# A change to a kernel

A Trainium2 kernel in Tile. Each change is traced through the code before it is run; then its result is given, and at the end why.

## The inputs

From the reference program:

~~~python
D_MODEL = 2048
BATCH = 1
SEQ = 256
DEPTH = 1
HEAD_DIM = 128
N_HEADS_DIFF = 6
N_HEADS_MOBA = 4
N_HEADS_DIL = 6
N_SELF_HEADS = N_HEADS_DIFF + N_HEADS_MOBA + N_HEADS_DIL
W_DIFF = N_HEADS_DIFF * HEAD_DIM
W_MOBA = N_HEADS_MOBA * HEAD_DIM
W_DIL = N_HEADS_DIL * HEAD_DIM
MIX_WIDTH = W_DIFF + W_MOBA + W_DIL
DIFF_QK_DIM = HEAD_DIM // 2
Q_BLOCK = 128
MOBA_BLOCK = 256
MOBA_TOPK = 3
MOBA_Q_CHUNK = 64
DIL_PAIRS = ((128, 1), (512, 4), (2048, 16))
DIL_BLOCK = 128
N_BUCKETS = 32
REL_MAX_DIST = 2048
N_MEM = 256
N_MEM_HEADS = 4
MEM_WIDTH = N_MEM_HEADS * HEAD_DIM
D_FF = 5632
CONV_WIDTH = 3
NORM_EPS = 1e-6
NEG_INF = -1e30
kernel_name = 'hybrid_diff_moba_dilated_trunk'
_drawn_inputs = setup_inputs
def setup_inputs(seed: int = 0) -> dict:
    key = jax.random.key(seed)
    ks = jax.random.split(key, 19)
    f32 = jnp.float32
    def w(k, shape, fan_in):
        return jax.random.normal(k, shape, f32) * fan_in ** -0.5
    def gain(k, shape):
        return 1.0 + 0.02 * jax.random.normal(k, shape, f32)
    return {
        'x': jax.random.normal(ks[0], (BATCH, SEQ, D_MODEL), f32),
        'mem': jax.random.normal(ks[1], (BATCH, N_MEM, D_MODEL), f32),
        'w_in': w(ks[2], (DEPTH, D_MODEL, 3 * MIX_WIDTH), D_MODEL),
        'w_out': w(ks[3], (DEPTH, MIX_WIDTH, D_MODEL), MIX_WIDTH),
        'g_mix': gain(ks[4], (DEPTH, D_MODEL)),
        'diff_lambda': 0.1 * jax.random.normal(ks[5], (DEPTH, 4, DIFF_QK_DIM), f32),
        'diff_subln': gain(ks[6], (DEPTH, HEAD_DIM)),
        'rel_bias_table': 0.3 * jax.random.normal(ks[7], (N_BUCKETS, N_SELF_HEADS), f32),
        'g_cross': gain(ks[8], (DEPTH, D_MODEL)),
        'g_mem': gain(ks[9], (DEPTH, D_MODEL)),
        'w_cq': w(ks[10], (DEPTH, D_MODEL, MEM_WIDTH), D_MODEL),
        'w_ckv': w(ks[11], (DEPTH, D_MODEL, 2 * MEM_WIDTH), D_MODEL),
        'w_co': w(ks[12], (DEPTH, MEM_WIDTH, D_MODEL), MEM_WIDTH),
        'g_ffn': gain(ks[13], (DEPTH, D_MODEL)),
        'w_up': w(ks[14], (DEPTH, D_MODEL, 2 * D_FF), D_MODEL),
        'conv_w': w(ks[15], (DEPTH, CONV_WIDTH, D_FF), CONV_WIDTH),
        'conv_b': 0.01 * jax.random.normal(ks[16], (DEPTH, D_FF), f32),
        'w_down': w(ks[17], (DEPTH, D_FF, D_MODEL), D_FF),
        'g_final': gain(ks[18], (D_MODEL,)),
    }
def setup_inputs(seed=0):
    import zlib
    import numpy as np
    out = dict(_drawn_inputs(seed))
    spreads = {}
    factors = {'g_mix': 3.32,
     'diff_subln': 5.417,
     'g_cross': 8.0,
     'g_mem': 8.0,
     'g_ffn': 4.043,
     'conv_b': 28.277,
     'g_final': 8.083}
    for name, (base, spread) in spreads.items():
        noise = np.random.default_rng([zlib.crc32(name.encode()), seed]).standard_normal(out[name].shape)
        drawn = base * np.exp(spread * noise) if base else spread * noise
        out[name] = __import__('jax').numpy.asarray(drawn.astype(out[name].dtype))
    for name, factor in factors.items():
        out[name] = (out[name] * factor).astype(out[name].dtype)
    return out
~~~

## The kernel

This version passes the check below. Parts that the changes do not touch are left out, as marked.

~~~python
import math
from contextlib import ExitStack
import numpy as np
import concourse.bass as bass
import concourse.tile as tile
from concourse import mybir
from concourse.masks import make_identity
from concourse._compat import with_exitstack
F32 = mybir.dt.float32
F32R = mybir.dt.float32r
AF = mybir.ActivationFunctionType
ALU = mybir.AluOpType
AX = mybir.AxisListType
P = 128
D = 2048
S = 256
NT = 2
KD = D // P
HA, HB, HC = 6, 4, 6
NH = HA + HB + HC
DFF = 5632
KF = DFF // P
CW = 3
NMH = 4
MW = NMH * P
NBUCK = 32
EPS = 1e-6
NEG = -1.0e30
LAM_INIT = 0.8 - 0.6 * math.exp(-0.3 * 0)
HALF = 1024
NRAW = 3
# ... lines 32 to 34 left out
MIX, MEM, CROSS, FFN = range(4)
BUCKET_AT = list(range(17)) + [22, 30, 40, 54, 73, 99, 134, 182, 246]
RL = 384
def bias_constants():
# ... lines 39 to 42 left out
    add = np.full((NH, RL), NEG, np.float32)
# ... lines 44 to 49 left out
def trunk(ctx, tc, x, mem, w_in, w_out, g_mix, diff_lambda, diff_subln, rel_bias_table, g_cross, g_mem,
          w_cq, w_ckv, w_co, g_ffn, w_up, conv_w, conv_b, w_down, g_final, onehot, biasadd, out):
    nc = tc.nc
    PE, DVE, ACT, POOL, SP = nc.tensor, nc.vector, nc.scalar, nc.gpsimd, nc.sync
    PSUM = bass.MemoryType.PSUM
    cst = ctx.enter_context(tc.tile_pool(name="cst", bufs=1))
    wpool = ctx.enter_context(tc.tile_pool(name="wpool", bufs=1))
    tmp = ctx.enter_context(tc.tile_pool(name="tmp", bufs=1))
    buf0 = ctx.enter_context(tc.tile_pool(name="buf0", bufs=1))
# ... lines 59 to 61 left out
    buf1 = att_ctx.enter_context(tc.tile_pool(name="buf1", bufs=1))
    head_ctx = ExitStack()
    pools = {"att": head_ctx.enter_context(tc.tile_pool(name="heads", bufs=1)), "nqk": 16, "nv": 2}
    ctx.enter_context(tc.manual_schedule())
    def acc_tile():
        return psum.tile([P, 512], F32, tag="acc", name="acc", bufs=NACC)
    def at_tile():
        return psum.tile([P, 512], F32, tag="at", name="at", bufs=8 - NACC)
    turn = [0]
    def any_tile():
        turn[0] += 1
        return (acc_tile if turn[0] % 8 < NACC else at_tile)()
# ... lines 74 to 81 stand in the diff
    def wsrc(w, row0, nk, col0, ncol):
        pitch = w.shape[-1]
        return bass.AP(tensor=w.tensor, offset=w.offset + row0 * pitch + col0,
                       ap=[[pitch, P], [P * pitch, nk], [1, ncol]])
    def load(p, parts=1):
        p.raw = wpool.tile([P, 2 * HALF], F32, tag="raw", name="raw", bufs=NRAW)
        at = 0
        for src in p.srcs:
            n = 1
            for _, c in src.ap[1:]:
                n *= c
            dst = p.raw[:, at:at + n]
            if len(src.ap) == 3:
                dst = dst.rearrange("p (k n) -> p k n", k=src.ap[1][1])
            if parts == 1:
                SP.dma_start(dst, src)
            else:
                m = src.ap[1][1] // 2
                for h in range(2):
                    half = bass.AP(tensor=src.tensor, offset=src.offset + h * m * src.ap[1][0],
                                   ap=[list(src.ap[0]), [src.ap[1][0], m], list(src.ap[2])])
# ... lines 103 to 118 stand in the diff
    POOL.memset(mhalf, -0.5)
    gT = cst.tile([P, 4, KD], F32, name="gT")
    def rstd_of(ss, n, width, r=None):
        ms = small(width, f"ms{width}")
        DVE.tensor_scalar(ms, ss, 1.0 / n, EPS, op0=ALU.mult, op1=ALU.add)
        if r is None:
# ... lines 125 to 159 stand in the diff
        def mm(pi):
            def f(p, h):
                hi, lo = (a.rearrange("p (k n) -> p k n", k=2) for a in p.parts[h])
                for n in range(4):
                    if pi == 0 and h == 0:
                        accs[n] = bank()
                    for j in range(2):
                        k = 4 * pi + 2 * h + j
                        xk = src()[:, k, :]
                        PE.matmul(accs[n], hi[:, j, n * P:(n + 1) * P], xk, start=(k == 0), stop=False)
                        PE.matmul(accs[n][:, :S], lo[:, j, n * P:(n + 1) * P], xk[:, :S], start=False,
                                  stop=(k == rows - 1))
                    if pi == rows // 4 - 1 and h == 1:
                        evac(n, accs[n])
            return f
        for pi in range(rows // 4):
            pieces.append(Piece([wsrc(w, pi * 512, 4, col0, 512)], mm(pi)))
    def astat_chunk(w, col0, ncol, src, evac, korder):
# ... lines 178 to 180 left out
        last = len(korder) // nk - 1
        def mm(pi):
            def f(p, h):
                hi, lo = (a.rearrange("p (k n) -> p k n", k=nkh) for a in p.parts[h])
                for t in range(NT):
                    if pi == 0 and h == 0:
                        accs[t] = acc_tile()
                    o = accs[t][:, :ncol]
                    for j in range(nkh):
                        i = nk * pi + nkh * h + j
                        k = korder[i]
                        xh = src()[:, k, t * P:(t + 1) * P]
                        xl = src()[:, k, S + t * P:S + (t + 1) * P]
                        PE.matmul(o, xh, hi[:, j, :], start=(i == 0), stop=False)
                        PE.matmul(o, xh, lo[:, j, :], start=False, stop=False)
                        PE.matmul(o, xl, hi[:, j, :], start=False, stop=(i == len(korder) - 1))
                    if pi == last and h == 1:
                        evac(t, o)
            return f
        for pi in range(last + 1):
            ks = korder[pi * nk:(pi + 1) * nk]
            srcs, at = [], 0
            while at < nk:
# ... lines 204 to 206 left out
                srcs.append(wsrc(w, ks[at] * P, n, col0, ncol))
                at += n
            pieces.append(Piece(srcs, mm(pi)))
    def merge(a):
        t = tmp.tile([P, S], F32, tag="mg", name="mg", bufs=4)
# ... lines 212 to 376 stand in the diff
            ncol = min(512, nheads * P - done)
            key = (tag, done // 512)
            def evac(t, o, key=key, ncol=ncol):
                if t == 0:
                    vN[key] = pools["att"].tile([P, NT, 512], F32, tag="v", name="v", bufs=pools["nv"])
# ... lines 382 to 391 stand in the diff
    group(C0, HC, HA + HB, "C", P ** -0.5)
# ... lines 393 to 413 stand in the diff
        def evac(t, o):
            xc = xbig[:, t, c * 512:(c + 1) * 512]
            DVE.tensor_tensor(xc, o, xc, op=ALU.add)
            square_sum(xc, ss[:, 4 * t + c:4 * t + c + 1])
        return evac
    korder = list(range(HA)) + list(range(HA + HB, NH)) + list(range(HA, HA + HB))
    astat_chunk(w_out, 0, 512, lambda: mixed["t"], add_out(0, ss1), korder)
    memdone = now()
    for c in range(1, 4):
        astat_chunk(w_out, c * 512, 512, lambda: mixed["t"], add_out(c, ss1), korder)
    ssm = small(8, "ssm", 1)
    memx = {}
    def load_mem(i):
# ... lines 427 to 539 stand in the diff
        o = outs[t, 2 * h + n]
        wh, wl = hi[:, n * 512:(n + 1) * 512], lo[:, n * 512:(n + 1) * 512]
        PE.matmul(o, ah, wh, start=(k == 0), stop=False)
        PE.matmul(o, ah, wl, start=False, stop=False)
        PE.matmul(o, al, wh, start=False, stop=(k == KF - 1))
    ss3 = small(8, "ss3", 1)
    fin = {}
    def down(k):
        def f(p, h):
            if k == 0 and h == 0:
                for t in range(NT):
                    for n in range(4):
                        outs[t, n] = any_tile()
            fin[k] = p
            if k < KF - TAIL:
                for t in range(NT):
                    for n in range(2):
                        down_mm(p, k, h, t, n)
            elif k == KF - 1 and h == 1:
                for t in range(NT):
                    for n in range(4):
                        for kk in range(KF - TAIL, KF):
                            down_mm(fin[kk], kk, n // 2, t, n % 2)
                        xc = xbig[:, t, n * 512:(n + 1) * 512]
                        DVE.tensor_tensor(xc, outs[t, n], xc, op=ALU.add)
                        square_sum(xc, ss3[:, 4 * t + n:4 * t + n + 1])
                        DVE.tensor_tensor(xc, xc, gfin["t"][:, n * 512:(n + 1) * 512], op=ALU.mult)
                    tot = small(1, "tot3", 2)
                    DVE.reduce_sum(tot, ss3[:, 4 * t:4 * t + 4], axis=AX.X)
                    r = rstd_of(tot, D, 1)
                    for n in range(4):
                        xc = xbig[:, t, n * 512:(n + 1) * 512]
                        if n % 2:
                            ACT.activation(xc, xc, AF.Copy, scale=r)
                        else:
                            DVE.tensor_scalar_mul(xc, xc, r)
                        SP.dma_start(out[t * P:(t + 1) * P, n * 512:(n + 1) * 512], xc)
# ... lines 577 to 588 stand in the diff
    nload = 0
    xv = x.rearrange("(t p) d -> p t d", p=P)
    for c in range(4):
        SP.dma_start(xbig[:, :, c * 512:(c + 1) * 512], xv[:, :, c * 512:(c + 1) * 512])
        if nload < NRAW:
            load(pieces[nload], 1 if nload else 2)
# ... lines 595 to 603 stand in the diff
    subg = cst.tile([P, 1], F32, name="subg")
    POOL.dma_start(subg, bass.AP(tensor=diff_subln.tensor, offset=diff_subln.offset, ap=[[1, P], [1, 1]]))
    cw = pools["att"].tile([P, NT, 512], F32, tag="v", name="v", bufs=pools["nv"])[:KF, 0, :].rearrange("p (j n) -> p j n", j=CW + 1)
    POOL.dma_start(cw[:, :CW, :], conv_w.rearrange("j (n p) -> n j p", p=P))
    POOL.dma_start(cw[:, CW, :], conv_b.rearrange("(n p) -> n p", p=P))
    convT = cst.tile([P, KF, CW + 1], F32, name="convT")
    pg = at_tile()
    PE.transpose(pg[:, :4 * KD], g4, ident[:4 * KD, :4 * KD])
# ... lines 612 to 630 stand in the diff
        e = small(2, "lamsum", 1)
        for i in range(2):
            j = tmp.tile([P, 64], F32, tag="lj", name="lj", bufs=1)
            DVE.tensor_tensor_reduce(out=j, in0=lp[:, 2 * i, :], in1=lp[:, 2 * i + 1, :], scale=1.0, scalar=0.0,
                                     op0=ALU.mult, op1=ALU.add, accum_out=e[:, i:i + 1])
        ACT.activation(e, e, AF.Exp)
        DVE.tensor_tensor(lam, e[:, 0:1], e[:, 1:2], op=ALU.subtract)
# ... lines 638 to 663 stand in the diff
         "w_co", "g_ffn", "w_up", "conv_w", "conv_b", "w_down"}
def kernel(**inputs):
    import concourse.bacc as bacc
    from concourse.bass_utils import run_bass_kernel_spmd
# ... lines 668 to 674 left out
    onehot, add = bias_constants()
    arrays["in_onehot"], arrays["in_biasadd"] = onehot, add
    for name, a in arrays.items():
        args.append(nc.dram_tensor(name, a.shape, mybir.dt.from_np(a.dtype), kind="ExternalInput").ap())
    args.append(nc.dram_tensor("out_0", (S, D), F32, kind="ExternalOutput").ap())
# ... lines 680 to 683 left out
~~~

## The check

Each version is built for the chip and then run in the instruction-level simulator with its race detector on. The run must end, and the outputs must be finite and agree with the reference within bounds. A version can fail by a data race, a semaphore race, a deadlock, NaN or inf, wrong values, a read of memory that it has not written, or a refusal by the build. The simulator fills memory that was never written with NaN and refuses most reads of bytes that still belong to an earlier tile. Tile gives a tile its slot at its first write; tiles of one tag take their slots in the order in which the code first writes them, while other ready work may be reordered; a deadlock over slots is found when the kernel is built.

## Change 1, to the kernel above

~~~diff
--- before.py
+++ after.py
@@ -74,8 +74,8 @@
     def small(n, name, bufs=4):
         return tmp.tile([P, n], F32, tag=f"sm_{name}", name=name, bufs=bufs)
     class Piece:
-        def __init__(self, srcs, mm, split=None):
-            self.srcs, self.mm, self.split = srcs, mm, split
+        def __init__(self, srcs, mm, extra=None):
+            self.srcs, self.mm, self.extra = srcs, mm, extra
             self.raw = None
             self.parts = [None, None]
     pieces = []
@@ -103,16 +103,26 @@
                     SP.dma_start(dst[:, h * m:(h + 1) * m, :], half)
             at += n
         assert at == 2 * HALF
-    def split(p, h):
-        if p.split is not None:
-            p.split(p, h)
-            return
-        src = p.raw[:, h * HALF:(h + 1) * HALF]
+    def split_hi(p, h):
         hi = wpool.tile([P, HALF], F32R, tag="hi", name="hi", bufs=NSPLIT)
         lo = wpool.tile([P, HALF], F32R, tag="lo", name="lo", bufs=NSPLIT)
-        ACT.copy(hi, src)
-        DVE.tensor_tensor(lo, src, hi.bitcast(F32), op=ALU.subtract)
+        ACT.copy(hi, p.raw[:, h * HALF:(h + 1) * HALF])
         p.parts[h] = (hi, lo)
+        if p.extra is not None and h == 0:
+            p.extra[0]()
+    def split_lo(p, h):
+        hi, lo = p.parts[h]
+        DVE.tensor_tensor(lo, p.raw[:, h * HALF:(h + 1) * HALF], hi.bitcast(F32), op=ALU.subtract)
+        if p.extra is not None and h == 0:
+            p.extra[1]()
+    pre, post = {}, {}
+    def before(i, f):
+        pre.setdefault(i, []).append(f)
+    def after(i, f):
+        post.setdefault(i, []).append(f)
+    def now():
+        return 2 * len(pieces)
+    cur = [0]
     ident = cst.tile([P, P], F32, name="ident")
     make_identity(nc, ident)
     mhalf = cst.tile([P, 1], F32, name="mhalf")
@@ -125,35 +135,52 @@
             r = small(width, f"rstd{width}")
         POOL.tensor_tensor(r, ms, mhalf.to_broadcast([P, width]) if width > 1 else mhalf, op=ALU.pow)
         return r
-    def put(src, g, dst, t, c):
-        p = at_tile()
-        for j in range(4):
-            PE.transpose(p[:, j * P:(j + 1) * P], src[:, j * P:(j + 1) * P], ident)
-        xg = tmp.tile([P, 4, P], F32, tag="xg", name="xg", bufs=3)
-        gain = gT[:, g, 4 * c:4 * c + 4]
-        DVE.tensor_tensor(xg, p.rearrange("p (k n) -> p k n", k=4), gain[:, :, None].to_broadcast([P, 4, P]),
-                          op=ALU.mult)
-        hi = dst[:, 4 * c:4 * c + 4, t * P:(t + 1) * P]
-        lo = dst[:, 4 * c:4 * c + 4, S + t * P:S + (t + 1) * P]
-        ACT.copy(hi, xg)
-        DVE.tensor_tensor(lo, xg, hi.bitcast(F32), op=ALU.subtract)
+    def put_steps(src, g, dst, t, c):
+        st = {}
+        def turn():
+            st["p"] = at_tile()
+            for j in range(4):
+                PE.transpose(st["p"][:, j * P:(j + 1) * P], src()[:, j * P:(j + 1) * P], ident)
+        def gain():
+            st["x"] = tmp.tile([P, 4, P], F32, tag="xg", name="xg", bufs=3)
+            gk = gT[:, g, 4 * c:4 * c + 4]
+            DVE.tensor_tensor(st["x"], st["p"].rearrange("p (k n) -> p k n", k=4),
+                              gk[:, :, None].to_broadcast([P, 4, P]), op=ALU.mult)
+        def high():
+            st["hi"] = dst()[:, 4 * c:4 * c + 4, t * P:(t + 1) * P]
+            ACT.copy(st["hi"], st["x"])
+        def low():
+            lo = dst()[:, 4 * c:4 * c + 4, S + t * P:S + (t + 1) * P]
+            DVE.tensor_tensor(lo, st["x"], st["hi"].bitcast(F32), op=ALU.subtract)
+        return turn, gain, high, low
+    def put(i, src, g, dst, t, c):
+        turn, gain, high, low = put_steps(src, g, dst, t, c)
+        after(i, turn)
+        before(i + 1, gain)
+        after(i + 1, high)
+        before(i + 2, low)
     rcol, rrow = {}, {}
-    def norm_factors(key, ss):
-        tot = small(2, "tot")
-        DVE.reduce_sum(tot, ss.rearrange("p (t c) -> p t c", t=2), axis=AX.X)
-        rcol[key] = tmp.tile([P, 2], F32, name=f"rcol_{key}")
-        rstd_of(tot, D, 2, rcol[key])
-        if key == "last":
-            return
-        p = at_tile()
-        for t in range(NT):
-            PE.matmul(p[:, t * P:(t + 1) * P], rcol[key][:, t:t + 1].to_broadcast([P, P]), ident, start=True,
-                      stop=True)
-        rrow[key] = tmp.tile([P, S], F32, tag="rrow", name="rrow", bufs=2)
-        ACT.copy(rrow[key], p[:, :S])
-    def square_sum(src, acc):
+    def norm_factors(i, key, ss):
+        st = {}
+        def column():
+            tot = small(2, "tot")
+            DVE.reduce_sum(tot, ss.rearrange("p (t c) -> p t c", t=2), axis=AX.X)
+            rcol[key] = tmp.tile([P, 2], F32, name=f"rcol_{key}")
+            rstd_of(tot, D, 2, rcol[key])
+        def turn():
+            st["p"] = at_tile()
+            for t in range(NT):
+                PE.matmul(st["p"][:, t * P:(t + 1) * P], rcol[key][:, t:t + 1].to_broadcast([P, P]), ident,
+                          start=True, stop=True)
+        def row():
+            rrow[key] = tmp.tile([P, S], F32, tag="rrow", name="rrow", bufs=2)
+            ACT.copy(rrow[key], st["p"][:, :S])
+        before(i, column)
+        after(i + 1, turn)
+        after(i + 2, row)
+    def square_sum(src, acc, n=512):
         junk = tmp.tile([P, 512], mybir.dt.bfloat16, tag="junk", name="junk", bufs=2)
-        ACT.activation(junk, src, AF.Square, accum_out=acc)
+        ACT.activation(junk[:, :n], src, AF.Square, accum_out=acc)
     def wstat_chunk(w, col0, ncol, src, evac, rows=KD, bank=acc_tile):
         accs = [None] * 4
         assert ncol == 512
@@ -212,165 +239,197 @@
         ACT.copy(t, a[:, S:])
         DVE.tensor_tensor(t, a[:, :S], t, op=ALU.add)
         return t
-    def merge_to(dst, a, scale, row):
-        DVE.scalar_tensor_tensor(dst, merge(a), scale, row, op0=ALU.mult, op1=ALU.mult)
+    def merge_to(n, place, a, scale, key):
+        m = merge(a)
+        before(cur[0] + 1 + n // 2, lambda: DVE.scalar_tensor_tensor(place(), m, scale, rrow[key], op0=ALU.mult,
+                                                                     op1=ALU.mult))
     qT, kT, vN = {}, {}, {}
+    hT = {}
     mixed = {}
     cross = {}
     lam = small(1, "lam", 1)
     bias_dram = dram.tile([NH, P, RL], F32, name="bias_dram")
-    BT, ST = {}, {}
+    BT = {}
     def load_bias(h):
-        BT[h] = pools["att"].tile([P, S], F32, tag="bias", name="bias", bufs=4)
+        BT[h] = pools["att"].tile([P, S], F32, tag="bias", name="bias", bufs=5)
         src = bass.AP(tensor=bias_dram.tensor, offset=bias_dram.offset + h * P * RL + 127,
                       ap=[[RL - 1, P], [1, S]])
         SP.dma_start(BT[h], src)
-    def store_mixed(h, dst, o, scale=None):
-        hi, lo = dst[:, h, :S], dst[:, h, S:]
-        if scale is None:
-            ACT.activation(hi, o, AF.Copy)
-            DVE.tensor_tensor(lo, o, hi.bitcast(F32), op=ALU.subtract)
-        else:
-            ACT.activation(hi, o, AF.Copy, scale=scale)
-            DVE.scalar_tensor_tensor(lo, o, scale, hi.bitcast(F32), op0=ALU.mult, op1=ALU.subtract)
+    def store_high(h, dst, o, scale=1.0):
+        ACT.activation(dst[:, h, :S], o, AF.Copy, scale=scale)
+    def store_low(h, dst, o, scale=1.0):
+        DVE.scalar_tensor_tensor(dst[:, h, S:], o, scale, dst[:, h, :S].bitcast(F32), op0=ALU.mult,
+                                 op1=ALU.subtract)
+    SEG = (slice(0, P), slice(P, 3 * P))
     def scores(q, k, lo=0, hi=P):
         sp = at_tile()
-        PE.matmul(sp[:, :P], q[lo:hi, :P], k[lo:hi, :P], start=True, stop=True)
-        PE.matmul(sp[:, P:3 * P], q[lo:hi, P:], k[lo:hi, :], start=True, stop=True)
+        PE.matmul(sp[:, SEG[0]], q[lo:hi, :P], k[lo:hi, :P], start=True, stop=True)
+        PE.matmul(sp[:, SEG[1]], q[lo:hi, P:], k[lo:hi, :], start=True, stop=True)
         return sp
-    def exps(sp, b, m, l, o):
-        s = pools["att"].tile([P, RL], F32, tag="s", name="s", bufs=4)
-        DVE.tensor_tensor_reduce(out=s[:, :P], in0=sp[:, :P], in1=b[:, P:], scale=1.0, scalar=-3.0e38,
-                                 op0=ALU.add, op1=ALU.max, accum_out=m[:, o:o + 1])
-        DVE.tensor_tensor_reduce(out=s[:, P:3 * P], in0=sp[:, P:3 * P], in1=b, scale=1.0, scalar=-3.0e38,
-                                 op0=ALU.add, op1=ALU.max, accum_out=m[:, o + 1:o + 2])
-        nm = small(2, "nm")
-        DVE.tensor_scalar_mul(nm, m[:, o:o + 2], -1.0)
-        for t, sl in enumerate((slice(0, P), slice(P, 3 * P))):
-            ACT.activation(s[:, sl], s[:, sl], AF.Exp, bias=nm[:, t:t + 1], accum_out=l[:, o + t:o + t + 1])
+    def biased(sp, b, nm):
+        s = pools["att"].tile([P, RL], F32, tag="s", name="s", bufs=3)
+        m = small(2, "m")
+        for t, bt in enumerate((b[:, P:], b)):
+            DVE.tensor_tensor_reduce(out=s[:, SEG[t]], in0=sp[:, SEG[t]], in1=bt, scale=1.0, scalar=-3.0e38,
+                                     op0=ALU.add, op1=ALU.max, accum_out=m[:, t:t + 1])
+        DVE.tensor_scalar_mul(nm, m, -1.0)
         return s
+    def exps(s, nm, l):
+        for t in range(2):
+            ACT.activation(s[:, SEG[t]], s[:, SEG[t]], AF.Exp, bias=nm[:, t:t + 1], accum_out=l[:, t:t + 1])
     def transposed(s):
         pt = at_tile()
         for j in range(3):
             PE.transpose(pt[:, j * P:(j + 1) * P], s[:, j * P:(j + 1) * P], ident)
-        t = pools["att"].tile([P, RL], F32, tag="pt", name="pt", bufs=2)
+        return pt
+    def copied(pt):
+        t = pools["att"].tile([P, RL], F32, tag="pt", name="pt", bufs=4)
         ACT.copy(t, pt[:, :3 * P])
         return t
-    SEG = (slice(0, P), slice(P, 3 * P))
-    def plain_head(h, v, vcol):
-        def s1():
-            ST[h] = scores(qT[h], kT[h])
-            m, l = small(2, "m2"), small(2, "l2")
-            s = exps(ST[h], BT[h], m, l, 0)
+    def set_in(st, key, f):
+        st[key] = f()
+    def plain_head(i, h, v, vcol, ipv=0):
+        st = {}
+        def softmax():
+            st["nm"], st["l"] = small(2, "nm"), small(2, "l2")
+            st["s"] = biased(st["sp"], BT[h], st["nm"])
+        def normal():
             r = small(2, "r2")
-            DVE.reciprocal(r, l)
-            for t in range(2):
-                DVE.tensor_scalar_mul(s[:, SEG[t]], s[:, SEG[t]], r[:, t:t + 1])
-            ST[h] = s
-        def s2():
-            ST[h] = transposed(ST[h])
-        def s3():
-            pt, vv = ST.pop(h), vN[v]
-            o = at_tile()
+            DVE.reciprocal(r, st["l"])
+            for t in range(2):
+                DVE.tensor_scalar_mul(st["s"][:, SEG[t]], st["s"][:, SEG[t]], r[:, t:t + 1])
+        def pv():
+            pt, vv = st["pt"], vN[v]
+            st["o"] = o = at_tile()
             c = slice(vcol * P, (vcol + 1) * P)
             PE.matmul(o[:, :S], vv[:, 0, c], pt[:, :S], start=True, stop=False)
             PE.matmul(o[:, P:S], vv[:, 1, c], pt[:, S:3 * P], start=False, stop=True)
-            store_mixed(h, mixed["t"], o[:, :S])
-        return [s1, s2, s3]
-    def diff_head(h, v, vcol):
-        def s1():
-            sp = [scores(qT[h], kT[h], 64 * c, 64 * c + 64) for c in range(2)]
-            m, l = small(4, "m4"), small(4, "l4")
-            s = [exps(sp[c], BT[h], m, l, 2 * c) for c in range(2)]
-            r = small(4, "r4")
-            DVE.reciprocal(r, l)
-            rl = small(2, "rl")
+        after(i, lambda: set_in(st, "sp", lambda: scores(qT[h], kT[h])))
+        before(i + 1, softmax)
+        after(i + 1, lambda: exps(st["s"], st["nm"], st["l"]))
+        before(i + 2, normal)
+        after(i + 2, lambda: set_in(st, "tp", lambda: transposed(st["s"])))
+        after(i + 3, lambda: set_in(st, "pt", lambda: copied(st["tp"])))
+        j = max(i + 4, ipv)
+        after(j, pv)
+        after(j + 1, lambda: store_high(h, mixed["t"], st["o"][:, :S]))
+        before(j + 2, lambda: store_low(h, mixed["t"], st["o"][:, :S]))
+    def diff_head(i, h, v, vcol):
+        st = {}
+        def score():
+            st["sp"] = [scores(qT[h], kT[h], 64 * c, 64 * c + 64) for c in range(2)]
+        def softmax():
+            st["nm"], st["l"] = small(4, "nm4"), small(4, "l4")
+            st["s"] = [biased(st["sp"][c], BT[h], st["nm"][:, 2 * c:2 * c + 2]) for c in range(2)]
+        def exp():
+            for c in range(2):
+                exps(st["s"][c], st["nm"][:, 2 * c:2 * c + 2], st["l"][:, 2 * c:2 * c + 2])
+        def normal():
+            r, rl = small(4, "r4"), small(2, "rl")
+            DVE.reciprocal(r, st["l"])
             DVE.tensor_scalar_mul(rl, r[:, 2:], lam)
-            for t in range(2):
-                DVE.tensor_scalar_mul(s[1][:, SEG[t]], s[1][:, SEG[t]], rl[:, t:t + 1])
-                DVE.scalar_tensor_tensor(s[0][:, SEG[t]], s[0][:, SEG[t]], r[:, t:t + 1], s[1][:, SEG[t]],
+            s0, s1 = st["s"]
+            for t in range(2):
+                DVE.tensor_scalar_mul(s1[:, SEG[t]], s1[:, SEG[t]], rl[:, t:t + 1])
+            for t in range(2):
+                DVE.scalar_tensor_tensor(s0[:, SEG[t]], s0[:, SEG[t]], r[:, t:t + 1], s1[:, SEG[t]],
                                          op0=ALU.mult, op1=ALU.subtract)
-            ST[h] = s[0]
-        def s2():
-            ST[h] = transposed(ST[h])
-        def s3():
-            pt, vv = ST[h], vN[v]
-            o = at_tile()
+        def pv():
+            pt, vv = st["pt"], vN[v]
+            st["o"] = o = at_tile()
             c = slice(vcol * P, (vcol + 1) * P)
             PE.matmul(o[:, :P], pt[:, :P], vv[:, 0, c], start=True, stop=True)
             PE.matmul(o[:, P:S], pt[:, P:S], vv[:, 0, c], start=True, stop=False)
             PE.matmul(o[:, P:S], pt[:, S:3 * P], vv[:, 1, c], start=False, stop=True)
-            ss = small(2, "ss2")
-            for t in range(2):
-                square_sum_small(o[:, t * P:(t + 1) * P], ss[:, t:t + 1])
-            r = rstd_of(ss, P, 2)
-            on = pools["att"].tile([P, S], F32, tag="on", name="on", bufs=2)
-            for t in range(2):
-                DVE.tensor_scalar_mul(on[:, t * P:(t + 1) * P], o[:, t * P:(t + 1) * P], r[:, t:t + 1])
-            ST[h] = on
-        def s4():
-            on = ST.pop(h)
-            o = at_tile()
-            for t in range(2):
-                PE.transpose(o[:, t * P:(t + 1) * P], on[:, t * P:(t + 1) * P], ident)
-            store_mixed(h, mixed["t"], o[:, :S], scale=subg)
-        return [s1, s2, s3, s4]
-    def square_sum_small(src, acc):
-        junk = tmp.tile([P, 512], mybir.dt.bfloat16, tag="junk", name="junk", bufs=2)
-        ACT.activation(junk[:, :P], src, AF.Square, accum_out=acc)
-    def cross_head(h):
-        def s1():
-            sp = at_tile()
+        def square():
+            st["ss"] = small(2, "ss2")
+            for t in range(2):
+                square_sum(st["o"][:, t * P:(t + 1) * P], st["ss"][:, t:t + 1], P)
+        def factor():
+            st["r"] = rstd_of(st["ss"], P, 2)
+        def subnorm():
+            st["on"] = pools["att"].tile([P, S], F32, tag="on", name="on", bufs=2)
+            for t in range(2):
+                DVE.tensor_scalar_mul(st["on"][:, t * P:(t + 1) * P], st["o"][:, t * P:(t + 1) * P],
+                                      st["r"][:, t:t + 1])
+        def turn():
+            st["ot"] = at_tile()
+            for t in range(2):
+                PE.transpose(st["ot"][:, t * P:(t + 1) * P], st["on"][:, t * P:(t + 1) * P], ident)
+        after(i, score)
+        before(i + 1, softmax)
+        after(i + 1, exp)
+        before(i + 2, normal)
+        after(i + 2, lambda: set_in(st, "tp", lambda: transposed(st["s"][0])))
+        after(i + 3, lambda: set_in(st, "pt", lambda: copied(st["tp"])))
+        after(i + 4, pv)
+        after(i + 5, square)
+        before(i + 6, factor)
+        before(i + 7, subnorm)
+        after(i + 7, turn)
+        after(i + 8, lambda: store_high(h, mixed["t"], st["ot"][:, :S], subg))
+        before(i + 9, lambda: store_low(h, mixed["t"], st["ot"][:, :S], subg))
+    def cross_head(i, h, ipv):
+        st = {}
+        def score():
+            st["sp"] = sp = at_tile()
             for t in range(2):
                 PE.matmul(sp[:, t * S:(t + 1) * S], qT["x", h][:, t * P:(t + 1) * P], kT["x", h], start=True,
                           stop=True)
-            m, nm, l, r = small(2, "m2"), small(2, "nm"), small(2, "l2"), small(2, "r2")
-            DVE.tensor_reduce(m, sp.rearrange("p (t n) -> p t n", t=2), axis=AX.X, op=ALU.max)
-            DVE.tensor_scalar_mul(nm, m, -1.0)
-            s = pools["att"].tile([P, 512], F32, tag="s", name="s", bufs=4)
+        def maxima():
+            m, st["nm"] = small(2, "m"), small(2, "nm")
+            DVE.tensor_reduce(m, st["sp"].rearrange("p (t n) -> p t n", t=2), axis=AX.X, op=ALU.max)
+            DVE.tensor_scalar_mul(st["nm"], m, -1.0)
+        def exp():
+            st["s"] = pools["att"].tile([P, 512], F32, tag="s", name="s", bufs=4)
+            st["l"] = small(2, "l2")
             for t in range(2):
                 sl = slice(t * S, (t + 1) * S)
-                ACT.activation(s[:, sl], sp[:, sl], AF.Exp, bias=nm[:, t:t + 1], accum_out=l[:, t:t + 1])
-            DVE.reciprocal(r, l)
+                ACT.activation(st["s"][:, sl], st["sp"][:, sl], AF.Exp, bias=st["nm"][:, t:t + 1],
+                               accum_out=st["l"][:, t:t + 1])
+        def normal():
+            r = small(2, "r2")
+            DVE.reciprocal(r, st["l"])
             for t in range(2):
                 sl = slice(t * S, (t + 1) * S)
-                DVE.tensor_scalar_mul(s[:, sl], s[:, sl], r[:, t:t + 1])
-            ST["x", h] = s
-        def s2():
-            s = ST["x", h]
-            pt = at_tile()
+                DVE.tensor_scalar_mul(st["s"][:, sl], st["s"][:, sl], r[:, t:t + 1])
+        def turn():
+            st["tp"] = at_tile()
             for t in range(2):
                 for kb in range(2):
-                    PE.transpose(pt[:, (2 * kb + t) * P:(2 * kb + t + 1) * P],
-                                 s[:, (2 * t + kb) * P:(2 * t + kb + 1) * P], ident)
-            t = pools["att"].tile([P, 512], F32, tag="ptx", name="ptx", bufs=4)
-            ACT.copy(t, pt)
-            ST["x", h] = t
-        def s3():
-            pt, vv = ST.pop(("x", h)), vN["x"]
-            o = at_tile()
+                    PE.transpose(st["tp"][:, (2 * kb + t) * P:(2 * kb + t + 1) * P],
+                                 st["s"][:, (2 * t + kb) * P:(2 * t + kb + 1) * P], ident)
+        def copy():
+            st["pt"] = pools["att"].tile([P, 512], F32, tag="ptx", name="ptx", bufs=4)
+            ACT.copy(st["pt"], st["tp"])
+        def pv():
+            vv = vN["x", h // 2]
+            st["o"] = o = at_tile()
+            c = slice((h % 2) * P, (h % 2 + 1) * P)
             for kb in range(2):
-                PE.matmul(o[:, :S], vv[:, kb, h * P:(h + 1) * P], pt[:, kb * S:(kb + 1) * S], start=(kb == 0),
+                PE.matmul(o[:, :S], vv[:, kb, c], st["pt"][:, kb * S:(kb + 1) * S], start=(kb == 0),
                           stop=(kb == 1))
-            store_mixed(h, cross["t"], o[:, :S])
-        return [s1, s2, s3]
-    hT = {}
-    side = {}
-    def at_half(i, f):
-        side.setdefault(i, []).append(f)
-    def now():
-        return 2 * len(pieces)
-    x1 = {}
+            if h == 0:
+                cross["t"] = pools["att"].tile([P, NMH, 2 * S], F32R, tag="crossT", name="crossT")
+        after(i, score)
+        before(i + 1, maxima)
+        after(i + 1, exp)
+        before(i + 2, normal)
+        after(i + 2, turn)
+        after(i + 3, copy)
+        after(ipv, pv)
+        after(ipv, lambda: store_high(h, cross["t"], st["o"][:, :S]))
+        after(ipv, lambda: store_low(h, cross["t"], st["o"][:, :S]))
     def group(col0, nheads, h0, tag, qscale):
         def put(dst, h, scale):
-            def f(a):
+            def f(n, a):
                 dst[h] = pools["att"].tile([P, S], F32, tag="qk", name="qk", bufs=pools["nqk"])
-                merge_to(dst[h], a, scale, rrow["x"])
+                merge_to(n, lambda: dst[h], a, scale, "x")
             return f
         puts = [put(qT, h0 + i, qscale) for i in range(nheads)] + [put(kT, h0 + i, 1.0) for i in range(nheads)]
         for c in range(2 * nheads // 4):
             wstat_chunk(w_in, col0 + c * 512, 512, lambda: hT["h"],
-                        lambda n, a, c=c: puts[4 * c + n](a))
+                        lambda n, a, c=c: puts[4 * c + n](n, a))
         vcol = col0 + 2 * nheads * P
         done = 0
         while done < nheads * P:
@@ -382,10 +441,6 @@
                 ACT.activation(vN[key][:, t, :ncol], o, AF.Copy, scale=rcol["x"][:, t:t + 1])
             astat_chunk(w_in, vcol + done, ncol, lambda: hT["h"], evac, list(range(KD)))
             done += ncol
-    def spread(heads, start, every, gap):
-        for i, stages in enumerate(heads):
-            for s, f in enumerate(stages):
-                at_half(start + i * every + s * gap, f)
     A0, B0, C0 = 0, 3 * HA * P, 3 * (HA + HB) * P
     group(A0, HA, 0, "A", 64 ** -0.5)
     startA = now()
@@ -393,21 +448,19 @@
     startC = now()
     group(B0, HB, HA, "B", P ** -0.5)
     startB = now() - 8
-    headsA = [diff_head(h, ("A", h // 4), h % 4) for h in range(HA)]
-    headsC = [plain_head(HA + HB + h, ("C", h // 4), h % 4) for h in range(HC)]
-    headsB = [plain_head(HA + h, ("B", 0), h) for h in range(HB)]
-    for i in range(HA):
-        at_half(max(0, startA - 6 + 2 * i), lambda h=i: load_bias(h))
-    for i in range(HC):
-        at_half(startC - 6 + 2 * i, lambda h=HA + HB + i: load_bias(h))
-    for i in range(HB):
-        at_half(startB - 4 + 2 * i, lambda h=HA + i: load_bias(h))
-    spread(headsA, startA, 3, 3)
-    spread(headsC, startC, 2, 2)
-    for i, (f1, f2, f3) in enumerate(headsB):
-        at_half(startB + 2 * i + 1, f1)
-        at_half(startB + 2 * i + 3, f2)
-        at_half(startB + max(2 * i + 5, 8 + i), f3)
+    order = []
+    for h in range(HA):
+        order.append((startA + 6 * h, h))
+        diff_head(startA + 6 * h, h, ("A", h // 4), h % 4)
+    for j in range(HC):
+        order.append((startC + 3 * j, HA + HB + j))
+        plain_head(startC + 3 * j, HA + HB + j, ("C", j // 4), j % 4)
+    for j in range(HB):
+        i = startB + (0, 2, 3, 5)[j]
+        order.append((i, HA + j))
+        plain_head(i, HA + j, ("B", 0), j, startB + 8)
+    for i, h in order:
+        after(i - 6, lambda h=h: load_bias(h))
     ss1 = small(8, "ss1", 1)
     xbig = cst.tile([P, NT, D], F32, name="xbig")
     def add_out(c, ss):
@@ -427,113 +480,107 @@
         memx[i] = cst.tile([P, D // 2], F32, tag="mem", name="memx")
         t, h = divmod(i, 2)
         SP.dma_start(memx[i], mem[t * P:(t + 1) * P, h * (D // 2):(h + 1) * (D // 2)])
-    def put_mem(i, c):
-        if (i, c) == (0, 0):
-            hT["mem"] = buf0.tile([P, KD, 2 * S], F32R, tag="hT", name="hT")
+    def new_mem():
+        hT["mem"] = buf0.tile([P, KD, 2 * S], F32R, tag="hT", name="hT")
+    after(8, lambda: load_mem(0))
+    before(memdone, new_mem)
+    for i in range(4):
         t, h = divmod(i, 2)
-        m = memx[i][:, c * 512:(c + 1) * 512]
-        square_sum(m, ssm[:, 2 * i + c:2 * i + c + 1])
-        put(m, MEM, hT["mem"], t, 2 * h + c)
-    at_half(8, lambda: load_mem(0))
-    for i in range(4):
         for c in range(2):
-            at_half(memdone + 6 * i + 2 * c, lambda i=i, c=c: put_mem(i, c))
+            def part(i=i, c=c):
+                return memx[i][:, c * 512:(c + 1) * 512]
+            after(memdone + 6 * i + 2 * c,
+                  lambda i=i, c=c, part=part: square_sum(part(), ssm[:, 2 * i + c:2 * i + c + 1]))
+            put(memdone + 6 * i + 2 * c, part, MEM, lambda: hT["mem"], t, 2 * h + c)
         if i:
-            at_half(memdone + 6 * i - 4, lambda i=i: load_mem(i))
-    at_half(memdone + 21, lambda: norm_factors("mem", ssm))
+            after(memdone + 6 * i - 4, lambda i=i: load_mem(i))
+    norm_factors(memdone + 22, "mem", ssm)
     def open_cross():
         head_ctx.close()
         pools.update(att=att_ctx.enter_context(tc.tile_pool(name="cross", bufs=1)), nqk=8, nv=1)
     startX = now()
-    at_half(startX - 1, open_cross)
+    after(startX - 1, open_cross)
     wstat_chunk(w_ckv, 0, 512, lambda: hT["mem"], lambda n, a: put_qk(kT, n, a, 1.0, "mem"))
     def put_qk(dst, n, a, scale, key):
         dst["x", n] = pools["att"].tile([P, S], F32, tag="qk", name="qk", bufs=pools["nqk"])
-        merge_to(dst["x", n], a, scale, rrow[key])
-    def put_x1(t, c):
-        if (t, c) == (0, 0):
-            hT["h1"] = buf1.tile([P, KD, 2 * S], F32R, tag="hT", name="hT")
-        put(xbig[:, t, c * 512:(c + 1) * 512], CROSS, hT["h1"], t, c)
+        merge_to(n, lambda: dst["x", n], a, scale, key)
+    def xpart(t, c):
+        return lambda: xbig[:, t, c * 512:(c + 1) * 512]
+    def new_h1():
+        hT["h1"] = buf1.tile([P, KD, 2 * S], F32R, tag="hT", name="hT")
+    before(startX, new_h1)
     for i in range(8):
-        at_half(startX + i, lambda t=i % 2, c=i // 2: put_x1(t, c))
-    at_half(startX + 6, lambda: norm_factors("x1", ss1))
+        put(startX + i, xpart(i % 2, i // 2), CROSS, lambda: hT["h1"], i % 2, i // 2)
+    norm_factors(startX + 8, "x1", ss1)
     wstat_chunk(w_cq, 0, 512, lambda: hT["h1"], lambda n, a: put_qk(qT, n, a, P ** -0.5, "x1"))
     startV = now()
-    def evac_v(t, o):
-        if t == 0:
-            vN["x"] = pools["att"].tile([P, NT, 512], F32, tag="v", name="v", bufs=pools["nv"])
-        ACT.activation(vN["x"][:, t, :], o, AF.Copy, scale=rcol["mem"][:, t:t + 1])
-    astat_chunk(w_ckv, MW, 512, lambda: hT["mem"], evac_v, list(range(KD)))
+    def evac_v(u):
+        def f(t, o):
+            if t == 0:
+                vN["x", u] = pools["att"].tile([P, NT, S], F32, tag="v", name="v", bufs=2)
+            ACT.activation(vN["x", u][:, t, :], o, AF.Copy, scale=rcol["mem"][:, t:t + 1])
+        return f
+    for u in range(2):
+        astat_chunk(w_ckv, MW + u * S, S, lambda: hT["mem"], evac_v(u), list(range(KD)))
     for h in range(NMH):
-        f1, f2, f3 = cross_head(h)
-        at_half(startV + h, f1)
-        at_half(startV + h + 3, f2)
-        at_half(startV + 7, f3)
-    def new_cross():
-        cross["t"] = pools["att"].tile([P, NMH, 2 * S], F32R, tag="crossT", name="crossT")
-    at_half(startV, new_cross)
+        cross_head(startV + h, h, startV + (5, 6, 7, 7)[h])
     ss2 = small(8, "ss2x", 1)
     startO = now()
     for c in range(4):
         astat_chunk(w_co, c * 512, 512, lambda: cross["t"], add_out(c, ss2), list(range(NMH)))
     startF = now()
     ffn = {}
-    def put_x2(t, c):
-        if (t, c) == (0, 0):
-            hT["h2"] = buf0.tile([P, KD, 2 * S], F32R, tag="hT", name="hT")
-        put(xbig[:, t, c * 512:(c + 1) * 512], FFN, hT["h2"], t, c)
+    def new_h2():
+        hT["h2"] = buf0.tile([P, KD, 2 * S], F32R, tag="hT", name="hT")
+    before(startO + 1, new_h2)
     for c in range(4):
         for t in range(NT):
-            at_half(startO + 2 * c + 2 + t, lambda t=t, c=c: put_x2(t, c))
+            put(startO + 2 * c + 2 + t, xpart(t, c), FFN, lambda: hT["h2"], t, c)
     def open_ffn():
         att_ctx.close()
         f = ctx.enter_context(tc.tile_pool(name="ffn", bufs=1))
         ffn["p"] = f
         ffn["a"] = f.tile([P, KF, S], F32, name="a")
-    at_half(startF, open_ffn)
-    at_half(startF + 4, lambda: norm_factors("x2", ss2))
+    after(startF, open_ffn)
+    norm_factors(startF + 2, "x2", ss2)
     gate = {}
-    def evac_g(n, a):
-        f = ffn["p"]
-        g = f.tile([P, S], F32, tag="g", name="g", bufs=2)
-        DVE.tensor_tensor(g, merge(a), rrow["x2"], op=ALU.mult)
-        c = f.tile([P, S], F32, tag="c", name="c", bufs=2)
-        DVE.tensor_scalar(c, g, convT[:, n, CW - 1:CW], convT[:, n, CW:CW + 1], op0=ALU.mult, op1=ALU.add)
-        for j in range(1, CW):
-            DVE.scalar_tensor_tensor(c[:, j:], g[:, :S - j], convT[:, n, CW - 1 - j:CW - j], c[:, j:],
-                                     op0=ALU.mult, op1=ALU.add)
-        s = f.tile([P, S], F32, tag="silu", name="silu", bufs=6)
-        ACT.activation(s, c, AF.Silu)
-        gate[n] = s
-    def evac_u(n, a):
-        f = ffn["p"]
-        u = f.tile([P, S], F32, tag="u", name="u", bufs=2)
-        DVE.tensor_tensor(u, merge(a), rrow["x2"], op=ALU.mult)
-        DVE.tensor_tensor(ffn["a"][:, n, :], u, gate.pop(n), op=ALU.mult)
+    def evac_g(c, n, a):
+        m = merge(a)
+        k = 4 * c + n
+        def conv():
+            DVE.tensor_tensor(m, m, rrow["x2"], op=ALU.mult)
+            gate[k] = y = ffn["p"].tile([P, S], F32, tag="y", name="y", bufs=6)
+            DVE.tensor_scalar(y, m, convT[:, k, CW - 1:CW], convT[:, k, CW:CW + 1], op0=ALU.mult, op1=ALU.add)
+            for j in range(1, CW):
+                DVE.scalar_tensor_tensor(y[:, j:], m[:, :S - j], convT[:, k, CW - 1 - j:CW - j], y[:, j:],
+                                         op0=ALU.mult, op1=ALU.add)
+        before(cur[0] + 1 + n, conv)
+        after(cur[0] + 1 + n, lambda: ACT.activation(gate[k], gate[k], AF.Silu))
+    def evac_u(c, n, a):
+        m = merge(a)
+        k = 4 * c + n
+        def gated():
+            DVE.tensor_tensor(m, m, rrow["x2"], op=ALU.mult)
+            DVE.tensor_tensor(ffn["a"][:, k, :], m, gate.pop(k), op=ALU.mult)
+        before(cur[0] + 1 + n, gated)
     for c in range(DFF // 512):
-        wstat_chunk(w_up, c * 512, 512, lambda: hT["h2"], lambda n, a, c=c: evac_g(4 * c + n, a),
+        wstat_chunk(w_up, c * 512, 512, lambda: hT["h2"], lambda n, a, c=c: evac_g(c, n, a),
                     bank=any_tile)
-        wstat_chunk(w_up, DFF + c * 512, 512, lambda: hT["h2"], lambda n, a, c=c: evac_u(4 * c + n, a),
+        wstat_chunk(w_up, DFF + c * 512, 512, lambda: hT["h2"], lambda n, a, c=c: evac_u(c, n, a),
                     bank=any_tile)
     startD = now()
     outs = {}
     parts = {}
     TAIL = 2
-    def a_parts(k):
+    def a_high(k):
         f = ffn["p"]
         hi = f.tile([P, S], F32R, tag="ah", name="ah", bufs=4)
         lo = f.tile([P, S], F32R, tag="al", name="al", bufs=4)
         ACT.copy(hi, ffn["a"][:, k, :])
+        parts[k] = hi, lo
+    def a_low(k):
+        hi, lo = parts[k]
         DVE.tensor_tensor(lo, ffn["a"][:, k, :], hi.bitcast(F32), op=ALU.subtract)
-        parts[k] = hi, lo
-    def down_split(k):
-        def f(p, h):
-            if h == 0:
-                a_parts(k)
-            p.split = None
-            split(p, h)
-            p.split = f
-        return f
     def down_mm(p, k, h, t, n):
         hi, lo = p.parts[h]
         ah, al = (a[:, t * P:(t + 1) * P] for a in parts[k])
@@ -577,12 +624,12 @@
         return f
     for k in range(KF):
         src = bass.AP(tensor=w_down.tensor, offset=w_down.offset + k * P * D, ap=[[D, P], [1, D]])
-        pieces.append(Piece([src], down(k), down_split(k)))
+        pieces.append(Piece([src], down(k), (lambda k=k: a_high(k), lambda k=k: a_low(k))))
     gfin = {}
     def load_final():
         gfin["t"] = ffn["p"].tile([P, D], F32, name="gfin")
         SP.dma_start(gfin["t"], bass.AP(tensor=g_final.tensor, offset=g_final.offset, ap=[[0, P], [1, D]]))
-    at_half(startF + 4, load_final)
+    after(startF + 4, load_final)
     g4 = pools["att"].tile([P, S], F32, tag="on", name="on", bufs=2)[:4 * KD, :P]
     for i, g in enumerate((g_mix, g_mem, g_cross, g_ffn)):
         ACT.dma_start(g4[i * KD:(i + 1) * KD, :], g.rearrange("(k p) -> k p", p=P))
@@ -595,9 +642,9 @@
             nload += 1
     table = cst.tile([NBUCK, NH], F32, name="table")
     POOL.dma_start(table, rel_bias_table)
-    oh = pools["att"].tile([P, RL], F32, tag="s", name="s", bufs=4)[:NBUCK]
+    oh = pools["att"].tile([P, RL], F32, tag="s", name="s", bufs=3)[:NBUCK]
     POOL.dma_start(oh, onehot)
-    badd = pools["att"].tile([P, RL], F32, tag="s", name="s", bufs=4)[:NH]
+    badd = pools["att"].tile([P, RL], F32, tag="s", name="s", bufs=3)[:NH]
     POOL.dma_start(badd, biasadd)
     lp = pools["att"].tile([P, S], F32, tag="on", name="on", bufs=2).rearrange("p (a b) -> p a b", a=4)
     POOL.dma_start(lp, bass.AP(tensor=diff_lambda.tensor, offset=diff_lambda.offset, ap=[[0, P], [64, 4], [1, 64]]))
@@ -612,19 +659,20 @@
     DVE.tensor_copy(gT.rearrange("p g k -> p (g k)"), pg[:, :4 * KD])
     hT["h"] = buf0.tile([P, KD, 2 * S], F32R, tag="hT", name="hT")
     ss0 = small(8, "ss0", 1)
-    def put_x(t, c):
-        put(xbig[:, t, c * 512:(c + 1) * 512], MIX, hT["h"], t, c)
     def square_x(c):
         for t in range(NT):
             square_sum(xbig[:, t, c * 512:(c + 1) * 512], ss0[:, 4 * t + c:4 * t + c + 1])
-    for t in range(NT):
-        put_x(t, 0)
+    def put_x(c):
+        steps = [put_steps(xpart(t, c), MIX, lambda: hT["h"], t, c) for t in range(NT)]
+        for fs in zip(*steps):
+            for f in fs:
+                f()
+    put_x(0)
     for c in range(1, 4):
-        for t in range(NT):
-            at_half(2 * c - 2, lambda t=t, c=c: put_x(t, c))
+        after(max(0, c - 1), lambda c=c: put_x(c))
     for c in range(4):
-        at_half(c + 1, lambda c=c: square_x(c))
-    at_half(4, lambda: norm_factors("x", ss0))
+        after(c + 1, lambda c=c: square_x(c))
+    norm_factors(5, "x", ss0)
     mixed["t"] = buf1.tile([P, KD, 2 * S], F32R, tag="hT", name="hT")
     def setup_small():
         DVE.tensor_scalar_mul(subg, subg, 1.0 - LAM_INIT)
@@ -638,26 +686,34 @@
         DVE.tensor_scalar_add(lam, lam, LAM_INIT)
         pr = at_tile()
         PE.matmul(pr[:NH, :RL], table, oh, start=True, stop=True)
-        rev = pools["att"].tile([P, RL], F32, tag="s", name="s", bufs=4)[:NH]
+        rev = pools["att"].tile([P, RL], F32, tag="s", name="s", bufs=3)[:NH]
         DVE.tensor_tensor(rev, pr[:NH, :RL], badd, op=ALU.add)
         POOL.dma_start(bias_dram, rev[:, None, :].to_broadcast([NH, P, RL]))
         pc = at_tile()
         for j in range(CW + 1):
             PE.transpose(pc[:, j * KF:(j + 1) * KF], cw[:, j, :], ident[:KF, :KF])
         DVE.tensor_copy(convT.rearrange("p n j -> p j n"), pc[:, :(CW + 1) * KF].rearrange("p (j n) -> p j n", n=KF))
-    at_half(8, setup_small)
+    after(9, setup_small)
     nsplit = 0
     for i in range(2 * len(pieces)):
+        cur[0] = i
+        new = []
         while nsplit < min(2 * len(pieces), i + 1 + min(LEAD, i + 1)):
             while nload < len(pieces) and nload <= nsplit // 2 + 1:
                 load(pieces[nload])
                 nload += 1
-            split(pieces[nsplit // 2], nsplit % 2)
+            new.append((pieces[nsplit // 2], nsplit % 2))
             nsplit += 1
+        for p, h in new:
+            split_hi(p, h)
+        for f in pre.pop(i, []):
+            f()
+        for p, h in new:
+            split_lo(p, h)
         pieces[i // 2].mm(pieces[i // 2], i % 2)
-        for f in side.pop(i, []):
+        for f in post.pop(i, []):
             f()
-    assert not side, sorted(side)
+    assert not pre and not post, (sorted(pre), sorted(post))
 _INS = ["x", "mem", "w_in", "w_out", "g_mix", "diff_lambda", "diff_subln", "rel_bias_table", "g_cross", "g_mem",
         "w_cq", "w_ckv", "w_co", "g_ffn", "w_up", "conv_w", "conv_b", "w_down", "g_final"]
 _DROP = {"x", "mem", "w_in", "w_out", "g_mix", "diff_lambda", "diff_subln", "g_cross", "g_mem", "w_cq", "w_ckv",
~~~

### Trace

1. The hunks, in order.
- `Piece`, `split_hi`/`split_lo`: the weight split is issued in two parts, tags "hi", "lo"; queues `pre`, `post`; counter `cur`.
- `put_steps`/`put`, `norm_factors`: staged over halves i to i+2; tags "at", "xg", "rrow".
- `merge_to`: the final multiply is deferred to `cur+1+n//2` and looks up `rrow[key]` then; "mg" tiles (bufs=4) live longer.
- Heads: staged; "s" bufs 4 to 3, "pt" 2 to 4, "bias" 4 to 5; "at" banks are held across halves.
- Head schedule: A every 6 halves, C every 3, B at offsets 0, 2, 3, 5.
- Memory and cross: `vN["x", u]` in two 256-wide tiles; `crossT` made in `pv`.
- FFN: `conv`, `gated` deferred; tag "y" bufs=6; `a_high`/`a_low` run from the split.
- Setup: `put_x(c)` moves from half 2c-2 to c-1; `setup_small` to half 9.
- Main loop order per half: `split_hi`, pre, `split_lo`, mm, post.

2. Half numbers. A 512-wide chunk is 4 pieces, 8 halves. Group A: 3 q/k chunks give 24; v 512 gives 8; v 256 gives 4 if a piece holds 8 k-rows (the `nk` lines are left out; `2 * HALF` = 2048 = 8 x 256). So startA = 36, startC = 72, group B adds 24 to 96, startB = 88, memdone = 104, startX = 128, startV = 144, startO = 152, startF = 160. NACC, NSPLIT and LEAD are left out.

3. Is `hT["h"]` written before it is read? Half i reads k = 2i, 2i+1. Chunk c holds k = 4c..4c+3 and is first read at half 2c; `put_x(c)` runs in post c-1. For c = 1, 2, 3: written at 0, 1, 2, read at 2, 4, 6. Closed. Squares run in post 1..4, `column` in pre 5, `row` in post 7; the first `merge_to` fires at cur = 7 and defers to pre 8 and 9, after `rrow["x"]` exists.

4. `hT["mem"]`: the last put has i = 3, c = 1, at 104+20 = 124, `low` at pre 126; first read is half 128. `column` at pre 126 follows the last square at post 124; `rcol`, `rrow["mem"]` exist by post 128, used at pre 136. `load_mem(1)` at post 106 follows `turn` of memx[0] part 1 in the same post list, so the single slot is freed first. `new_mem` at pre 104: the last reader of `hT["h"]` is half 95.

5. `hT["h1"]`: puts at 128..135; the last `low` (t=1, c=3) is at pre 137. `w_cq` starts at 136 reading k = 0, 1; chunk 3 is read at 142. Chunk 0 is finished at pre 131. `rrow["x1"]` at post 138, used at pre 144. The first write, `high` at post 129, follows the last read of `mixed` at half 127.

6. `hT["h2"]`: each `w_co` chunk is one piece, chunk c is added to `xbig` in mm of half 153+2c. `turn` runs at post 154+2c+t, after it. c = 3: turns at 160, 161, lows at pre 162, 163. `w_up` reads chunk c at 160+2c: chunk 2 (lows 160, 161) at 164, chunk 3 at 166, chunk 0 (lows 156, 157) at 160, chunk 1 (158, 159) at 162. All in order. `rrow["x2"]` at post 164, first `conv` at pre 168.

7. Does `mixed` fill before `w_out` reads it? `korder` is 0..5, 10..15, 6..9, two per half from 96. Head A5 starts at 66, low at pre 75. C5 starts at 87, low at pre 93. B heads start at 88, 90, 91, 93 with `ipv` = 96: j = 96, 96, 96, 97; lows at pre 98, 98, 98, 99. Heads 6, 7 are read at half 102. Closed. `vN[("B",0)]` is written in mm 95. Scores for B0 at post 88: `kT` is multiplied at pre 88 (n = 0, 1) and pre 89 (n = 2, 3); B0 needs n = 0. For cross: `qT` n = 0, 1 at pre 144, n = 2, 3 at pre 145; scores at post 144..147. `vN["x",0]` at mm 147, pv 149, 150; `vN["x",1]` at mm 151, pv post 151; `w_co` begins at 152.

8. Tag "s", 3 slots. Setup: `oh`, `badd`, `rev` make at most 3 at half 9. A head holds 2 from pre i+1 to post i+2, next head 6 later. Lives: C5 88-89, B0 89-90, B1 91-92, B2 92-93, B3 94-95; at most 2. "pt": B0..B3 wait for pv at 96, 97, and C5's is read at 91; copies at 90, 91, 93, 94, 96; the fifth takes C5's slot. "bias": loaded 6 ahead; at post 87 live are C5, B0, B1, B2, B3, and C4's was read at pre 85. Five of five.

9. "mg", 4 slots. A chunk's 4 merges are read by pre cur+4 at the latest, the next four come at cur+8. "y": 4 gates are popped by pre cur+12 (8 to the u chunk, then 4), the next gates start at cur+17. Fits.

10. Last up chunk and `a_high`. The last `evac_u` fires at cur = startD-1 and defers k = 40..43 to startD..startD+3. `a_high(k)` runs at about half startD+2k-LEAD; k = 40 is far later. k = 0 was written long before. "ah" with 4 slots covers splits ahead for small LEAD, as the old `a_parts` in the split did at the same halves.

11. PSUM "at" slots, 8 - NACC; `wstat_chunk` holds four `acc_tile` at once, so at most 4 remain. Tiles are written in code order, so a tile must find a slot whose release does not need work issued behind the waiting write on the same engine. Cross: sp0 lives post 144 to post 145, sp1 145-146, tp0 146-147, sp2 146-147, tp1 147-148, sp3 147-148, tp2 148-149. Post lists run head by head, so at post 147 head 0's copy precedes tp1, and head 2's exp precedes sp3: at most 3 to 4. Around 96: three `o` are written in post 96, last read by `store_low` at pre 98. Post 96 order: o0, o1, o2, then B3's copy of tp3 (written post 95): 4 asked for in code order. Post 97: o3 comes while o0, o1 and o2 wait for `store_low` at pre 98. In code order post 96 asks for 4 slots; with 3, o2 waits until ACT has run B3's copy, which is not behind it on PE. A heads: head h's `o` lives i+4 to pre i+7, next head's two scores post i+6 to pre i+7, `ot` post i+7: 3. Overlap with C0: `ot` to 75, sp 72-73, tp 74-75.

12. Deferred puts in the FFN start. `open_ffn` at post 160 closes `att_ctx`; puts use `tmp`, `buf0`, `psum`, not those pools. At 160 `w_up` takes four `any_tile` banks, held to 167, while `turn` at post 160, 161 and 163 needs "at". Four consecutive turns may all land on "at" when NACC = 4, and `turn[0]` starts at 0: first call gives 1, so acc, acc, acc, at. One "at" is held, three remain. With NACC = 4 this fits. Later chunks reuse banks read by `merge` inside evac, not deferred. The inner `def turn` does not touch the outer list used by `any_tile`.

13. Pool switch. `open_cross` at post 127; the last head work is pre 99. Tag "s" in the cross pool is `bufs=4`, "v" `bufs=2`, consistent within that pool. `store_high` passes `scale=1.0` or `subg`, both legal for an activation; one PSUM input per DVE instruction.

14. Forecast. No read precedes its write, and no tag overflows on the printed lines. The riskiest new access is the four "at" tiles asked for at post 96, closed by B3's `copied`, which is on ACT and not behind the waiting write on PE; NACC is not printed. SBUF growth in "pt" and "bias" is about 2.5 KiB net and the total cannot be formed. A pass is expected.

Verdict before the run: it passes the check (chance of passing: 66 in 100).

### Result

The version passed the check.

## Why change 1 passed

A near version deadlocked:

~~~text
DeadlockException: Deadlock detected!
Tile pt_3061 (needed by I-3062, InstTensorCopy from kernel.py::287) is waiting for a slot of tag 'pt' (without tag= or offset=, a tile's tag is its name) of pool 'heads' (bufs=2); all of that tag's slots are held by pt_2962, pt_3027.
Tile raw_3145 (needed by I-3146, InstDMACopy from kernel.py::97) is waiting for a slot of tag 'raw' (without tag= or offset=, a tile's tag is its name) of pool 'wpool' (bufs=3); all of that tag's slots are held by raw_2969, raw_3036, raw_3092.
If the tiles on a line above must be live at the same time, raise bufs= for their tag or give some of them another tag.
  line 736, in kernel: with tile.TileContext(nc) as tc:
~~~

From that version to this one:

~~~diff
--- before.py
+++ after.py
@@ -268,5 +268,5 @@
         return sp
     def biased(sp, b, nm):
-        s = pools["att"].tile([P, RL], F32, tag="s", name="s", bufs=4)
+        s = pools["att"].tile([P, RL], F32, tag="s", name="s", bufs=3)
         m = small(2, "m")
         for t, bt in enumerate((b[:, P:], b)):
@@ -284,5 +284,5 @@
         return pt
     def copied(pt):
-        t = pools["att"].tile([P, RL], F32, tag="pt", name="pt", bufs=2)
+        t = pools["att"].tile([P, RL], F32, tag="pt", name="pt", bufs=4)
         ACT.copy(t, pt[:, :3 * P])
         return t
@@ -643,7 +643,7 @@
     table = cst.tile([NBUCK, NH], F32, name="table")
     POOL.dma_start(table, rel_bias_table)
-    oh = pools["att"].tile([P, RL], F32, tag="s", name="s", bufs=4)[:NBUCK]
+    oh = pools["att"].tile([P, RL], F32, tag="s", name="s", bufs=3)[:NBUCK]
     POOL.dma_start(oh, onehot)
-    badd = pools["att"].tile([P, RL], F32, tag="s", name="s", bufs=4)[:NH]
+    badd = pools["att"].tile([P, RL], F32, tag="s", name="s", bufs=3)[:NH]
     POOL.dma_start(badd, biasadd)
     lp = pools["att"].tile([P, S], F32, tag="on", name="on", bufs=2).rearrange("p (a b) -> p a b", a=4)
@@ -687,5 +687,5 @@
         pr = at_tile()
         PE.matmul(pr[:NH, :RL], table, oh, start=True, stop=True)
-        rev = pools["att"].tile([P, RL], F32, tag="s", name="s", bufs=4)[:NH]
+        rev = pools["att"].tile([P, RL], F32, tag="s", name="s", bufs=3)[:NH]
         DVE.tensor_tensor(rev, pr[:NH, :RL], badd, op=ALU.add)
         POOL.dma_start(bias_dram, rev[:, None, :].to_broadcast([NH, P, RL]))
~~~

The place that the message names first is tag "pt" in pool "heads". In `plain_head`, `copied` writes a "pt" tile at post i+3, and `pv` reads it at post `max(i + 4, ipv)`. The B heads start at startB + 0, 2, 3, 5 with `ipv` = `startB + 8`. Their copies fall at startB + 3, 5, 6, 8, and their `pv` calls at startB + 8, 8, 8, 9. Three tiles are therefore written before any B `pv` runs. The fourth comes after three `pv` calls in the same post list. The peak is 3, and `tag="pt", name="pt", bufs=4` covers it.

The deciding rule is the check's: a tile takes its slot at first write, in code order, and a slot deadlock is found at build.

The near version had `bufs=2`. The message shows pt_3061 waiting while pt_2962 and pt_3027 hold both slots, by the count above B2 behind B0 and B1. Their `pv` needs `vN[("B", 0)]`, which `evac` writes with `ACT.activation` in half startB + 7, on the same engine as the stuck `ACT.copy` of post startB + 6 and after it. The "raw" line is likely the consequence. No program results, so nothing reaches a chip.

The kernel before the change passed with 2 slots although `f2` at startB + 3, 5, 7 asked for three tiles before the first `f3` at startB + 8. There the third copy was issued after the `evac` of half startB + 7, so `vN[("B", 0)]` did not stand behind it, and the first `f3` could free a slot. A version with `bufs=3` was not run.

The trace in hindsight. The forecast was right. Step 8 decided it, counting "pt" copies at 90, 91, 93, 94, 96 against 4 slots.

Step 9 holds in "popped by pre cur+12": `evac_u` fires at cur+8 and defers by 1+n, which gives cur+9 to cur+12. Step 14's "about 2.5 KiB net" names only "pt" (+3 KiB) and "bias" (+1 KiB), which give 4 KiB; 2.5 includes the dropped "s" slot (−1.5 KiB).

Steps 2, 10, 11 and 12 rested on left-out `nk`, LEAD, NSPLIT and NACC. The pass settles the PSUM slot and SBUF space doubts in the build and simulator.

To carry over. When a change restages a pipeline and delays a reader until a later producer (here `ipv`), count for each tag the tiles written before the first release, in code order, and compare the peak with `bufs`. Where the peak is larger, check whether the release needs work that is issued behind the waiting write on the same engine.
